# A change to a kernel

A Trainium2 kernel in raw Bass for eight cores. Each change is traced through the code before it is run; then its result is given, and at the end why.

## The inputs

From the reference program:

~~~python
D_MODEL = 1024
BATCH = 16
SEQ = 2048
DEPTH = 1
DEC_BATCH = 8
DEC_SEQ = 2048
PAST_LEN = 128
N_HEADS = 8
HEAD_DIM = 64
V_HEAD_DIM = 2 * HEAD_DIM
QK_WIDTH = 2 * N_HEADS * HEAD_DIM
V_WIDTH = N_HEADS * V_HEAD_DIM
N_FOURIER_GROUPS = 4
FOURIER_GROUP = 128
FOURIER_WIDTH = N_FOURIER_GROUPS * FOURIER_GROUP
IN_WIDTH = 2 * QK_WIDTH + V_WIDTH + FOURIER_WIDTH
N_BRANCHES = 2
D_FF = 4 * D_MODEL
ROPE_THETA = 10000.0
Q_BLOCK = 128
EPS = 1e-6
LAMBDA_STD = 0.1
kernel_name = "gated_diffattn_fnet_encoder"
def setup_inputs(seed: int = 0) -> dict:
    key = jax.random.key(seed)
    ks = jax.random.split(key, 20)
    f32 = jnp.float32
    def nrm(k, shape, scale):
        return jax.random.normal(k, shape, f32) * scale
    def gain(k, shape):
        return 1.0 + 0.02 * jax.random.normal(k, shape, f32)
    L = DEPTH
    return {
        "x_prompt": jax.random.normal(ks[0], (BATCH, SEQ, D_MODEL), f32),
        "x_sample": jax.random.normal(ks[1], (DEC_BATCH, DEC_SEQ, D_MODEL), f32),
        "g_mix": gain(ks[2], (L, D_MODEL)),
        "w_in": nrm(ks[3], (L, D_MODEL, IN_WIDTH), D_MODEL ** -0.5),
        "g_q": gain(ks[4], (L, HEAD_DIM)),
        "g_k": gain(ks[5], (L, HEAD_DIM)),
        "lam_q1": nrm(ks[6], (L, HEAD_DIM), LAMBDA_STD),
        "lam_k1": nrm(ks[7], (L, HEAD_DIM), LAMBDA_STD),
        "lam_q2": nrm(ks[8], (L, HEAD_DIM), LAMBDA_STD),
        "lam_k2": nrm(ks[9], (L, HEAD_DIM), LAMBDA_STD),
        "g_sub": gain(ks[10], (L, V_HEAD_DIM)),
        "w_attn_br": nrm(ks[11], (L, V_WIDTH, D_MODEL), V_WIDTH ** -0.5),
        "w_four_br": nrm(ks[12], (L, FOURIER_WIDTH, D_MODEL), FOURIER_WIDTH ** -0.5),
        "w_gate": nrm(ks[13], (L, D_MODEL, N_BRANCHES * D_MODEL), D_MODEL ** -0.5),
        "b_gate": nrm(ks[14], (L, N_BRANCHES * D_MODEL), 0.02),
        "w_out": nrm(ks[15], (L, D_MODEL, D_MODEL), D_MODEL ** -0.5),
        "g_mlp": gain(ks[16], (L, D_MODEL)),
        "w_up": nrm(ks[17], (L, D_MODEL, D_FF), D_MODEL ** -0.5),
        "w_down": nrm(ks[18], (L, D_FF, D_MODEL), D_FF ** -0.5),
    }
~~~

## The kernel

This version passes the check below. Parts that the changes do not touch are left out, as marked.

~~~python
import math
from contextlib import ExitStack
import numpy as np
import ml_dtypes
import concourse.bass as bass
import concourse.mybir as mybir
from concourse.bass_utils import run_bass_kernel_spmd
F32 = mybir.dt.float32
BF16 = mybir.dt.bfloat16
AF = mybir.ActivationFunctionType
ALU = mybir.AluOpType
AX = mybir.AxisListType
N_CORES = 8
SEQ = 2048
DM = 1024
NSEQ_CORE = 3
NT = SEQ // 128
NTC = SEQ // 512
EPS = 1e-6
LAMBDA_INIT = 0.8 - 0.6 * math.exp(-0.3 * 0)
ENGS = ("pe", "act", "dve", "pool", "sp")
EMBED_WAIT = True
class Instr:
    __slots__ = ("eng", "fn", "deps", "is_dma", "sem", "target", "signal")
    def __init__(self, eng, fn, is_dma=False):
        self.eng = eng
        self.fn = fn
        self.deps = []
        self.is_dma = is_dma
        self.sem = None
        self.target = 0
        self.signal = False
class Prog:
    def __init__(self, nc, stack):
        self.nc = nc
        self.stack = stack
        self.streams = {e: [] for e in ENGS}
        self.writer = {}
        self.readers = {}
        self.eng_sem = {}
        for e in ("pe", "act", "dve", "pool"):
            self.eng_sem[e] = stack.enter_context(nc.semaphore("ms_" + e))
        self.dma_sems = {}
# ... lines 44 to 59 left out
    def op(self, eng, fn, reads=(), writes=()):
        ins = Instr(eng, fn)
        self._track(ins, reads, writes)
        self.streams[eng].append(ins)
        return ins
    def dma(self, eng, fn, slot, reads=(), writes=()):
        ins = Instr(eng, fn, is_dma=True)
        if slot not in self.dma_sems:
            sem = self.stack.enter_context(self.nc.semaphore("dq%d" % len(self.dma_sems)))
            self.dma_sems[slot] = [sem, 0]
        ent = self.dma_sems[slot]
        ent[1] += 16
        ins.sem, ins.target = ent[0], ent[1]
        self._track(ins, reads, writes)
        self.streams[eng].append(ins)
        return ins
    @staticmethod
    def _needed(ins, dep, kind):
        if dep.is_dma:
            return True
        if dep.eng == ins.eng and not ins.is_dma:
            return ins.eng != "pe"
        return True
# ... lines 83 to 128 left out
CELL = 256
NPAIR = 14
O_P = 0
O_OB, O_SQ, O_RS = 28672, 29696, 30208
O_MIX = 31232
O_X1 = 35328
O_HB2 = (43520, 44544)
O_FRC = 43520
O_RL = 43520
O_H2T = 45568
O_QD = (49664, 50176)
O_KD = (50688, 52736)
O_V = (54784, 56832)
O_UT = 58880
O_OT = (75264, 79360)
O_LH, O_L1, O_L2, O_C, O_E = 83456, 84480, 85504, 86528, 87552
NRING = 4
O_RING = 88064
OVN = O_RING + NRING * 4096
P_HT, P_U, P_PREP = 0, 16384, 26624
P_X = (34816, 36864, 38912)
P_HB = (40960, 41984)
P_FR = 34816
P_QK = (43008, 45056)
P_T0, P_T1 = 43008, 50688
P_TB = 83456
P_COS, P_SIN = 54784, 75264
LAG = 2
GATE_AT = 150
NSLOT = 166
def ovc(lo, n):
    return [("ov", c) for c in range(lo // CELL, (lo + n + CELL - 1) // CELL)]
def build_program(nseq, debug=False):
    nc = bass.Bass("TRN2", target_bir_lowering=False)
    def din(name, shape, dt):
        return nc.dram_tensor(name, list(shape), dt, kind="ExternalInput").ap()
    def dscr(name, shape, dt):
        return nc.dram_tensor(name, list(shape), dt, kind="Internal").ap()
    x_d = din("x", [nseq * SEQ, DM], F32)
# ... lines 168 to 180 left out
    y_d = nc.dram_tensor("y", [nseq * SEQ, DM], F32, kind="ExternalOutput").ap()
# ... lines 182 to 185 left out
    wb_fo = dscr("wb_fo", [128, 4096], BF16)
# ... lines 187 to 193 left out
    fr_d = dscr("fr_s", [2, 128, 4, SEQ], BF16)
    with ExitStack() as st:
        P = Prog(nc, st)
        def sb(name, shape, dt):
            return st.enter_context(nc.sbuf_tensor("sb_" + name, list(shape), dt))
        pall = st.enter_context(nc.psum_tensor("pall", [128, 8, 512], F32))
# ... lines 200 to 202 left out
        sm = sb("sm", [128, 32], F32)
# ... lines 204 to 209 left out
        epsc = sm[:, 0:1]
# ... lines 211 to 213 left out
        def ovb(lo, n):
            return ov[:, lo:lo + n]
        def ovf(lo, n):
            return ov[:, lo:lo + n].bitcast(F32)
        def bank(i):
            return pall[:, i, :]
        def bres(i):
            return ("bank", i)
        def MM(out, lhsT, rhs, start, stop, reads, writes, tp=None):
            if tp is None:
                P.op("pe", lambda e: e.matmul(out, lhsT=lhsT, rhs=rhs, start=start, stop=stop), reads, writes)
            else:
                P.op("pe", lambda e: e.matmul(out, lhsT=lhsT, rhs=rhs, start=start, stop=stop, tile_position=tp), reads, writes)
        def TR(out, in_, reads, writes):
            P.op("pe", lambda e: e.transpose(out, in_, ident), reads + ["cmat"], writes)
        def ACT(out, in_, func, reads, writes, bias=None, scale=None, accum_out=None):
            kw = {}
            if bias is not None:
                kw["bias"] = bias
            if scale is not None:
                kw["scale"] = scale
            if accum_out is not None:
                kw["accum_out"] = accum_out
            P.op("act", lambda e: e.activation(out=out, in_=in_, func=func, **kw), reads, writes)
        def TT(out, in0, in1, op, reads, writes, eng="dve"):
            P.op(eng, lambda e: e.tensor_tensor(out=out, in0=in0, in1=in1, op=op), reads, writes)
        def STT(out, in0, scalar, in1, op0, op1, reads, writes, eng="dve"):
            P.op(eng, lambda e: e.scalar_tensor_tensor(out=out, in0=in0, scalar=scalar, in1=in1, op0=op0, op1=op1), reads, writes)
        def TS1(out, in0, scalar1, op0, reads, writes, eng="dve"):
            P.op(eng, lambda e: e.tensor_scalar(out=out, in0=in0, scalar1=scalar1, scalar2=None, op0=op0), reads, writes)
        def TS2(out, in0, scalar1, scalar2, op0, op1, reads, writes, eng="dve"):
            P.op(eng, lambda e: e.tensor_scalar(out=out, in0=in0, scalar1=scalar1, scalar2=scalar2, op0=op0, op1=op1), reads, writes)
        def CP(out, in_, reads, writes, eng="dve"):
            if eng == "act":
                ACT(out, in_, AF.Copy, reads, writes)
            else:
                P.op(eng, lambda e: e.tensor_copy(out=out, in_=in_), reads, writes)
        def RCP(out, in_, reads, writes):
            P.op("dve", lambda e: e.reciprocal(out=out, in_=in_), reads, writes)
        def DMA(q, out, in_, slot, reads, writes):
            P.dma(q, lambda e: e.dma_start(out=out, in_=in_), slot, reads=reads, writes=writes)
        DMA("sp", cmat[:], cmat_d, "c0", [], ["cmat"])
        DMA("sp", vecs[:], vecs_d, "c1", [], ["vecs"])
        DMA("sp", lams[:], lams_d, "c2", [], ["lams"])
        DMA("sp", nyq[:], nyq_d, "c4", [], ["nyq"])
        w_in_r = w_in_d.rearrange("(k p) n -> p k n", p=128)
        w_gate_r = w_gate_d.rearrange("(k p) n -> p k n", p=128)
        w_attn_r = w_attn_d.rearrange("(k p) n -> p k n", p=128)
        w_four_r = w_four_d.rearrange("(k p) n -> p k n", p=128)
        w_out_r = w_out_d.rearrange("(k p) n -> p k n", p=128)
        w_up_r = w_up_d.rearrange("(k p) n -> p k n", p=128)
        w_down_r = w_down_d.rearrange("(f p) n -> p f n", p=128)
        ncv = [0]
        def conv(dst, src, res, late=None):
            sl = ("cv", ncv[0])
            ncv[0] += 1
            fn = lambda: DMA("pool", dst, src, sl, [], [res])
            if late is None:
                fn()
            else:
                late.append(fn)
        late_list = []
        def conv_qk(n, after):
            hp, w = n // 2, n % 2
            d = wb_qk[hp].rearrange("p (w k n) -> p w k n", w=2, k=8)
            DMA("pool", d[:, w], w_in_r[:, :, w * 1024 + hp * 256:w * 1024 + (hp + 1) * 256], ("cvq", n), after, [("wqk", hp, w)])
        for jp in range(4):
            d = wb_g[jp].rearrange("p (w k n) -> p w k n", w=2, k=8)
            for w in range(2):
                conv(d[:, w], w_gate_r[:, :, w * 1024 + jp * 256:w * 1024 + (jp + 1) * 256], ("wg", jp, w), late_list)
        for ch in range(2):
            conv(wb_at[ch].rearrange("p (k n) -> p k n", k=8), w_attn_r[:, :, ch * 512:(ch + 1) * 512], ("wat", ch), late_list)
        conv(wb_fo.rearrange("p (k n) -> p k n", k=4), w_four_r, ("wfo",), late_list)
        for ch in range(2):
            conv(wb_out[ch].rearrange("p (k n) -> p k n", k=8), w_out_r[:, :, ch * 512:(ch + 1) * 512], ("wout", ch), late_list)
        for fg in range(8):
            conv(wb_up[fg].rearrange("p (k n) -> p k n", k=8), w_up_r[:, :, fg * 512:(fg + 1) * 512], ("wup", fg), late_list)
        for ch in range(2):
            for o in range(4):
                conv(wb_down[ch * 4 + o].rearrange("p (f n) -> p f n", f=8), w_down_r[:, o * 8:(o + 1) * 8, ch * 512:(ch + 1) * 512],
                     ("wdown", ch * 4 + o), late_list)
        for c, c0 in ((0, 2048), (2, 3072), (1, 2560)):
            conv(wb_vf[c].rearrange("p (k n) -> p k n", k=8), w_in_r[:, :, c0:c0 + 512], ("wvf", c), late_list)
        P.op("dve", lambda e: e.memset(epsc, EPS), [], ["sm_eps"])
        P.op("dve", lambda e: e.memset(lneps, math.log(EPS)), [], ["sm_lneps"])
        lt = ovf(0, 256)
        TT(lt[:, 0:64], lams[:, 0, :], lams[:, 1, :], ALU.mult, ["lams"], ovc(0, 256))
        TT(lt[:, 64:128], lams[:, 2, :], lams[:, 3, :], ALU.mult, ["lams"], ovc(0, 256))
        P.op("dve", lambda e: e.reduce_sum(out=sm[:, 4:5], in_=lt[:, 0:64], axis=AX.X), ovc(0, 256), ["sm_l0"])
        P.op("dve", lambda e: e.reduce_sum(out=sm[:, 5:6], in_=lt[:, 64:128], axis=AX.X), ovc(0, 256), ["sm_l1"])
        ACT(sm[:, 6:8], sm[:, 4:6], AF.Exp, ["sm_l0", "sm_l1"], ["sm_e"])
        TT(sm[:, 8:9], sm[:, 7:8], sm[:, 6:7], ALU.subtract, ["sm_e"], ["sm_d"])
        P.op("dve", lambda e: e.tensor_scalar_add(out=neglam, in0=sm[:, 8:9], scalar1=-LAMBDA_INIT), ["sm_d"], ["neglam"])
        P.op("dve", lambda e: e.tensor_scalar_mul(out=gsub8, in0=gsub, scalar1=1.0 - LAMBDA_INIT), ["vecs"], ["gsub8"])
        gm_bc = gm.unsqueeze(2).to_broadcast([128, 8, 128])
        gmlp_bc = gmlp.unsqueeze(2).to_broadcast([128, 8, 128])
        def rms_rstd(ss_col, rs_col, reads, tagw):
            ACT(sm[:, rs_col:rs_col + 1], sm[:, ss_col:ss_col + 1], AF.Ln, reads + ["sm_eps"], [tagw + "ln"], bias=epsc, scale=1.0 / DM)
            ACT(sm[:, rs_col:rs_col + 1], sm[:, rs_col:rs_col + 1], AF.Exp, [tagw + "ln"], [tagw], scale=-0.5)
        cur = [0]
        events = {}
        def at(slot, fn):
            assert slot >= cur[0], (slot, cur[0])
            events.setdefault(slot, []).append(fn)
        wlist = []
        windex = {}
        wrel = {}
        wnext = [0]
        def wadd(key, src, ncols, reads, q, view=None):
            windex[key] = len(wlist)
            wlist.append((src, ncols, reads, q, view))
        def wchunk_fill(s, qc):
            for ch in range(2):
                wadd((s, qc, "at", ch), wb_at[ch], 4096, [("wat", ch)], "sp")
            wadd((s, qc, "fo"), wb_fo, 4096, [("wfo",)], "sp")
            for ch in range(2):
                wadd((s, qc, "out", ch), wb_out[ch], 4096, [("wout", ch)], "sp")
            for fg in range(8):
                wadd((s, qc, "up", fg), wb_up[fg], 4096, [("wup", fg)], "sp")
            for i in range(8):
                wadd((s, qc, "down", i), wb_down[i], 4096, [("wdown", i)], "sp")
        for s in range(nseq):
            for c in (0, 2, 1):
                wadd((s, "vf", c), wb_vf[c], 4096, [("wvf", c)], "sp")
            wadd((s, "dft"), dft_d[1], 4096, [], "sp")
            for hp in range(4):
                wadd((s, "qk", hp), wb_qk[hp], 4096, [("wqk", hp, 0), ("wqk", hp, 1)], "sp")
            for qc in range(NTC):
                if qc > 0:
                    wchunk_fill(s, qc - 1)
                elif s > 0:
                    wchunk_fill(s - 1, NTC - 1)
                for jp in range(4):
                    wadd((s, qc, "g", jp), wb_g[jp], 4096, [("wg", jp, 0), ("wg", jp, 1)], "sp")
        wchunk_fill(nseq - 1, NTC - 1)
        def wissue(i):
            src, ncols, reads, q, view = wlist[i]
            if i < 3:
                return
            while any(r not in P.writer for r in reads):
                late_list.pop(0)()
            b = i % NRING
            lo = O_RING + b * 4096
            dst = ovb(lo, ncols)
            if view is not None:
                dst = dst.rearrange(view[0], **view[1])
            DMA(q, dst, src, ("ring", b, q), reads, [("ring", b)])
        def wpump():
            while wnext[0] < len(wlist):
                i = wnext[0]
                if i >= NRING and wrel.get(i - NRING, 1 << 30) > cur[0] - LAG:
                    break
                if i >= 3 and any(r not in P.writer for r in wlist[i][2]):
                    break
                wissue(i)
                wnext[0] += 1
        def wuse(key):
            i = windex[key]
            while wnext[0] <= i:
                j = wnext[0]
                assert j < NRING or (j - NRING) in wrel, (key, j)
                wissue(j)
                wnext[0] += 1
            return O_RING + (i % NRING) * 4096, [("ring", i % NRING)]
        def wdone(key):
            wrel[windex[key]] = cur[0]
        fill = [None, 0.0]
        def run_fill(credit):
            while fill[0] is not None and credit > 0:
                try:
                    c = next(fill[0])
                except StopIteration:
                    fill[0] = None
                    fill[1] = 0.0
                    return 0.0
                credit -= c
                fill[1] -= c
            return credit
        bcnt = [0]
        def nb():
            b = bcnt[0] % 8
            bcnt[0] += 1
            return b
        fcnt = [0]
        def fb():
            b = 6 + fcnt[0] % 2
            fcnt[0] += 1
            return b
        def chunk_fill(s, qc):
            r0 = s * SEQ + qc * 512
            oto = O_OT[qc % 2]
            DMA("sp", ovb(O_FRC, 2048).rearrange("p (g t) -> p g t", g=4), fr_d[s % 2, :, :, qc * 512:(qc + 1) * 512], "frc", [("frd", s % 2)], ovc(O_FRC, 2048))
            for j in range(8):
                if j % 4 == 0:
                    wlo, wr = wuse((s, qc, "at", j // 4))
                bA = fb()
                for hh in range(8):
                    MM(bank(bA), ovb(wlo + hh * 512 + (j % 4) * 128, 128), ovb(oto + hh * 512, 512), hh == 0, hh == 7,
                       ovc(oto + hh * 512, 512) + wr, [bres(bA)])
                    if hh == 3:
                        yield 4
                o_s0 = O_UT + j * 2048
                TT(ovf(o_s0, 1024), bank(bA), ovf(o_s0, 1024), ALU.mult, [bres(bA)] + ovc(o_s0, 1024), ovc(o_s0, 1024))
                if j % 4 == 3:
                    wdone((s, qc, "at", j // 4))
                yield 4
            DMA("pool", ovf(O_X1, 8192).rearrange("p (t d) -> p t d", t=4), x_d[r0:r0 + 512, :].rearrange("(t p) d -> p t d", p=128),
                "x1", [], ovc(O_X1, 8192))
            wlo, wr = wuse((s, qc, "fo"))
            for j in range(8):
                bB = fb()
                for g in range(4):
                    MM(bank(bB), ovb(wlo + g * 1024 + j * 128, 128), ovb(O_FRC + g * 512, 512), g == 0, g == 3,
                       ovc(O_FRC + g * 512, 512) + wr, [bres(bB)])
                o_s0, o_s1 = O_UT + j * 2048, O_UT + j * 2048 + 1024
                TT(ovf(o_s1, 1024), bank(bB), ovf(o_s1, 1024), ALU.mult, [bres(bB)] + ovc(o_s1, 1024), ovc(o_s1, 1024))
                TT(ovb(O_MIX + j * 512, 512), ovf(o_s0, 1024), ovf(o_s1, 1024), ALU.add, ovc(o_s0, 2048), ovc(O_MIX + j * 512, 512))
                yield 4
            wdone((s, qc, "fo"))
            def d_norm(tt):
                i = tt % 2
                xo = O_X1 + tt * 2048
                hb2 = ovb(O_HB2[i], 1024)
                c_hb2 = ovc(O_HB2[i], 1024)
                ACT(hb2, ovf(xo, 2048), AF.Square, ovc(xo, 2048), c_hb2 + [("ssy", i)], accum_out=sm[:, 14 + i:15 + i])
                rms_rstd(14 + i, 16 + i, [("ssy", i)], "rsy%d" % i)
                TS1(hb2, ovf(xo, 2048), sm[:, 16 + i:17 + i], ALU.mult, ovc(xo, 2048) + ["rsy%d" % i], c_hb2)
            def d_tr(tt):
                i = tt % 2
                hb2 = ovb(O_HB2[i], 1024)
                c_hb2 = ovc(O_HB2[i], 1024)
                b = fb()
                pt = bank(b).bitcast(BF16)
                for j in range(8):
                    TR(pt[:, j * 128:(j + 1) * 128], hb2[:, j * 128:(j + 1) * 128], c_hb2, [bres(b)])
                lo = O_H2T + tt * 1024
                TT(ovb(lo, 1024).rearrange("p (j t) -> p j t", j=8), pt.rearrange("p (j t) -> p j t", j=8), gmlp_bc, ALU.mult,
                   [bres(b), "vecs"], ovc(lo, 1024))
            wo = [wuse((s, qc, "out", ch)) for ch in range(2)]
            for tt in range(4):
                for ch in range(2):
                    wlo, wr = wo[ch]
                    b = fb()
                    for k in range(8):
                        MM(bank(b), ovb(O_MIX + k * 512 + tt * 128, 128), ovb(wlo + k * 512, 512), k == 0, k == 7,
                           ovc(O_MIX + k * 512, 512) + wr, [bres(b)])
                        if k == 3:
                            yield 4
                    xo = O_X1 + tt * 2048 + ch * 1024
                    TT(ovf(xo, 1024), bank(b), ovf(xo, 1024), ALU.add, [bres(b)] + ovc(xo, 1024), ovc(xo, 1024))
                    if tt == 3:
                        wdone((s, qc, "out", ch))
                    yield 4
                d_norm(tt)
                if tt >= 1:
                    d_tr(tt - 1)
                    yield 2
            yield 16
            d_tr(3)
            yield 6
            for fg in range(8):
                wlo, wr = wuse((s, qc, "up", fg))
                for f4 in range(4):
                    f = fg * 4 + f4
                    b = fb()
                    for k in range(8):
                        MM(bank(b), ovb(wlo + k * 512 + f4 * 128, 128),
                           ovb(O_H2T, 4096).rearrange("p (t k c) -> p t k c", t=4, k=8)[:, :, k, :], k == 0, k == 7,
                           ovc(O_H2T, 4096) + wr, [bres(b)])
                        if k == 3:
                            yield 4
                    rl = O_RL + (f % 4) * 512
                    if f % 2 == 0:
                        ACT(ovb(rl, 512), bank(b), AF.Relu, [bres(b)], ovc(rl, 512))
                    else:
                        TS1(ovb(rl, 512), bank(b), 0.0, ALU.max, [bres(b)], ovc(rl, 512))
                    TT(ovb(O_UT + f * 512, 512), ovb(rl, 512), ovb(rl, 512), ALU.mult, ovc(rl, 512), ovc(O_UT + f * 512, 512))
                    if f4 == 3:
                        wdone((s, qc, "up", fg))
                    yield 4
            for ch in range(2):
                for tt in range(4):
                    b = fb()
                    for o in range(4):
                        wlo, wr = wuse((s, qc, "down", ch * 4 + o))
                        for f8 in range(8):
                            f = o * 8 + f8
                            MM(bank(b), ovb(O_UT + f * 512 + tt * 128, 128), ovb(wlo + f8 * 512, 512), f == 0, f == 31,
                               ovc(O_UT + f * 512, 512) + wr, [bres(b)])
                            if f8 == 3:
                                yield 4
                        if tt == 3:
                            wdone((s, qc, "down", ch * 4 + o))
                        if o < 3:
                            yield 4
                    xo = O_X1 + tt * 2048 + ch * 1024
                    TT(ovf(xo, 1024), bank(b), ovf(xo, 1024), ALU.add, [bres(b)] + ovc(xo, 1024), ovc(xo, 1024))
                    yield 4
            DMA("pool", y_d[r0:r0 + 512, :].rearrange("(t p) d -> p t d", p=128),
                ovf(O_X1, 8192).rearrange("p (t d) -> p t d", t=4), "yst", ovc(O_X1, 8192), [("y", s, qc)])
        FILL_COST = 8 * 12 + 64 + 6 + 16 + 6 + 256 + 256
        def load_qk(h, qc):
            i = h % 2
            DMA("sp", ovb(O_QD[i], 512), q_d[h][:, qc * 512:(qc + 1) * 512], ("qd", i), [("qs", h)], ovc(O_QD[i], 512))
            DMA("sp", ovb(O_KD[i], 2048), k_d[h], ("kd", i), [("ks", h)], ovc(O_KD[i], 2048))
        def load_v(h):
            i = h % 2
            DMA("sp", ovb(O_V[i], 2048), v_d[h].rearrange("p k d -> p (k d)"), ("v", i), [("vs", h // 4)], ovc(O_V[i], 2048))
        B_S, B_O = 4, 5
        def slot_item(i):
            h, u = i // 18, i % 18
            if u == 4:
                return ("c", h - 1, 0) if 1 <= h <= 8 else None
            if u == 5:
                return ("m", h - 2, 0) if 2 <= h <= 8 else None
            if h >= 8:
                return None
            return ("u", h, u if u < 4 else u - 2)
        def prod(i):
            it = slot_item(i)
            if it is None:
                return
            kind, h, kt = it
            sl, bi = i % 2, h % 2
            if kind == "u":
                for m in range(2):
                    rows = slice(64 * m, 64 * m + 64)
                    MM(bank(2 * sl + m), ov[rows, O_KD[bi] + kt * 128:O_KD[bi] + (kt + 1) * 128], ov[rows, O_QD[bi]:O_QD[bi] + 512], True, True,
                       ovc(O_KD[bi] + kt * 128, 128) + ovc(O_QD[bi], 512), [bres(2 * sl + m)])
            elif kind == "c":
                for part in range(2):
                    for m, sel in ((0, sel1), (1, sel2)):
                        rows = slice(64 * m, 64 * m + 64)
                        MM(bank(2 * sl + m), sel[rows, :], ov[rows, O_LH + part * 512:O_LH + part * 512 + 512], part == 0, part == 1,
                           ovc(O_LH + part * 512, 512) + ["cmat"], [bres(2 * sl + m)])
            else:
                ms_mm(2 * sl)
        def ms_mm(b):
            MM(bank(b), onesm, ovb(O_SQ, 512), True, True, ovc(O_SQ, 512) + ["cmat"], [bres(b)])
        def ms_act(b):
            ACT(ovf(O_RS, 1024), bank(b), AF.Ln, [bres(b)], ovc(O_RS, 1024))
            ACT(ovf(O_RS, 1024), ovf(O_RS, 1024), AF.Exp, ovc(O_RS, 1024), ovc(O_RS, 1024), scale=-0.5)
        def plo(gp):
            return O_P + (gp % NPAIR) * 2048
        def cons(i, gp0):
            it = slot_item(i)
            if it is None:
                return
            kind, h, kt = it
            sl = i % 2
            if kind == "u":
                lo = plo(gp0 + 8 * h + kt // 2)
                u = kt % 2
                ACT(ovb(lo, 2048).rearrange("p (m u c) -> p m u c", m=2, u=2)[:, :, u, :], pall[:, 2 * sl:2 * sl + 2, :], AF.Exp,
                    [bres(2 * sl), bres(2 * sl + 1)], ovc(lo + u * 512, 512) + ovc(lo + 1024 + u * 512, 512), scale=0.125)
            elif kind == "c":
                ACT(ovf(O_L1, 2048).rearrange("p (m c) -> p m c", m=2), pall[:, 2 * sl:2 * sl + 2, :], AF.Ln,
                    [bres(2 * sl), bres(2 * sl + 1)], ovc(O_L1, 2048))
                TT(ovf(O_L2, 1024), ovf(O_L1, 1024), ovf(O_L2, 1024), ALU.subtract, ovc(O_L1, 2048), ovc(O_L2, 1024))
            else:
                ms_act(2 * sl)
        def sums(gp, j):
            lo = plo(gp)
            for g in range(4):
                MM(pall[32 * g:32 * g + 32, B_S, :], ones[:, 0:32], ovb(lo + g * 512, 512), j == 0, j == 7,
                   ovc(lo + g * 512, 512) + ["cmat"], [bres(B_S)], tp=(0, 32 * g))
        def cstep(step):
            if step == 0:
                CP(ovb(O_LH, 512), bank(B_S), [bres(B_S)], ovc(O_LH, 512))
                TT(ovb(O_LH + 512, 512), bank(B_S), ovb(O_LH, 512), ALU.subtract, [bres(B_S)] + ovc(O_LH, 512), ovc(O_LH + 512, 512))
            else:
                ACT(ovf(O_L2, 1024), ovf(O_L2, 1024), AF.Exp, ovc(O_L2, 1024), ovc(O_L2, 1024))
                TS1(ovb(O_C, 1024).rearrange("p (u c) -> p u c", u=2), ovf(O_L2, 1024).unsqueeze(1).to_broadcast([128, 2, 512]), neglam, ALU.mult,
                    ovc(O_L2, 1024) + ["neglam"], ovc(O_C, 1024))
                ACT(ovb(O_E, 512), ovf(O_L1, 1024), AF.Exp, ovc(O_L1, 1024) + ["sm_lneps"], ovc(O_E, 512), bias=lneps, scale=2.0)
        def comb(gp):
            lo = plo(gp)
            TT(ovb(lo + 1024, 1024), ovb(lo + 1024, 1024), ovb(O_C, 1024), ALU.mult, ovc(lo + 1024, 1024) + ovc(O_C, 1024), ovc(lo + 1024, 1024))
            TT(ovb(lo, 1024), ovb(lo, 1024), ovb(lo + 1024, 1024), ALU.add, ovc(lo, 2048), ovc(lo, 1024))
        def pv(h, gp, j):
            lo = plo(gp)
            for u in range(2):
                kt = 2 * j + u
                MM(bank(B_O), ovb(O_V[h % 2] + kt * 128, 128), ovb(lo + u * 512, 512), kt == 0, kt == 15,
                   ovc(O_V[h % 2], 2048) + ovc(lo + u * 512, 512), [bres(B_O)])
        def fin(h, qc, step):
            if step == 0:
                CP(ovf(O_OB, 1024), bank(B_O), [bres(B_O)], ovc(O_OB, 1024))
            elif step == 1:
                TT(ovf(O_RS, 1024), ovf(O_OB, 1024), ovf(O_OB, 1024), ALU.mult, ovc(O_OB, 1024), ovc(O_RS, 1024), eng="pool")
                TT(ovb(O_SQ, 512), ovf(O_RS, 1024), ovb(O_E, 512), ALU.add, ovc(O_RS, 1024) + ovc(O_E, 512), ovc(O_SQ, 512), eng="pool")
            else:
                lo = O_OT[qc % 2] + h * 512
                STT(ovb(lo, 512), ovf(O_OB, 1024), gsub8, ovf(O_RS, 1024), ALU.mult, ALU.mult,
                    ovc(O_OB, 1024) + ovc(O_RS, 1024) + ["gsub8"], ovc(lo, 512))
        gbanks = (6, 7, 0, 1, 2, 3)
        def gate_tile(s, qc, g):
            j, gi = g // 2, g % 2
            wlo, wr = wuse((s, qc, "g", j // 2))
            b = gbanks[g % 6]
            for k in range(8):
                MM(bank(b), ovb(wlo + gi * 2048 + k * 256 + (j % 2) * 128, 128),
                   ovb(O_H2T, 4096).rearrange("p (t k c) -> p t k c", t=4, k=8)[:, :, k, :], k == 0, k == 7,
                   ovc(O_H2T, 4096) + wr, [bres(b)])
            lo = O_UT + g * 1024
            ACT(ovf(lo, 1024), bank(b), AF.Sigmoid, [bres(b), "vecs"], ovc(lo, 1024), bias=bg[:, 8 * gi + j:8 * gi + j + 1], scale=1.0)
            if g % 4 == 3:
                wdone((s, qc, "g", j // 2))
        def run_events():
            for fn in events.pop(cur[0], ()):
                fn()
        pairs = [0]
        def attention(s, qc):
            base = cur[0]
            gp0 = pairs[0]
            pairs[0] += 64
            for h in range(8):
                b = base + 18 * h
                if h >= 1:
                    at(b + 5, lambda h=h: load_v(h))
                if h + 1 < 8 and h >= 1:
                    at(b, lambda h=h: load_qk(h + 1, qc))
                at(b + 20, lambda: cstep(0))
                at(b + 24, lambda: cstep(1))
                for j in range(8):
                    gp = gp0 + 8 * h + j
                    t = b + 25 + ((5 * j) // 4 if h < 7 else j)
                    at(t, lambda gp=gp: comb(gp))
                    at(t + 2, lambda h=h, gp=gp, j=j: pv(h, gp, j))
                if h < 7:
                    steps = ((0, 36), (1, 37), (2, 42))
                else:
                    steps = ((0, 35), (1, 36), (2, 42))
                    at(b + 40, lambda: (ms_mm(B_O), ms_act(B_O)))
                for stp, dt in steps:
                    at(b + dt, lambda h=h, stp=stp: fin(h, qc, stp))
            at(base + 128, lambda: DMA("sp", ovb(O_H2T, 4096), h_d[:, qc * 4096:(qc + 1) * 4096], "hc", [("hd",)], ovc(O_H2T, 4096)))
            if qc + 1 < NTC:
                at(base + 127, lambda: load_qk(0, qc + 1))
                at(base + 146, lambda: load_qk(1, qc + 1))
                at(base + 147, lambda: load_v(0))
            elif s + 1 < nseq:
                at(base + 143, lambda: (x_load(s + 1, 0), x_load(s + 1, 1)))
                at(base + 159, lambda: a0_norm(s + 1, 0))
                at(base + 162, lambda: a0_norm(s + 1, 1))
            prod(0)
            prod(1)
            credit = 0.0
            for i in range(NSLOT):
                cons(i, gp0)
                run_events()
                if i < GATE_AT:
                    if late_list and i % 11 == 0:
                        late_list.pop(0)()
                    if fill[0] is not None and i >= 4:
                        credit = run_fill(credit + fill[1] / max(1, GATE_AT - 1 - i) if i < GATE_AT - 1 else 1e9)
                else:
                    if i == GATE_AT:
                        assert fill[0] is None
                    gate_tile(s, qc, i - GATE_AT)
                if i % 2 == 1:
                    prod(i + 1)
                    prod(i + 2)
                    it = slot_item(i - 3) if i >= 3 else None
                    if it is not None and it[0] == "u" and it[2] == 14:
                        for j in range(8):
                            sums(gp0 + 8 * it[1] + j, j)
                wpump()
                cur[0] += 1
        def x_at(s, t):
            return 49664 + t * 2048 if s > 0 and t < 2 else P_X[t % 3]
        def hb_at(s, t):
            return (53760, 43520)[t] if s > 0 and t < 2 else P_HB[t % 2]
        def x_load(s, t):
            lo = x_at(s, t)
            DMA("sp", ovf(lo, 2048), x_d[s * SEQ + t * 128:s * SEQ + (t + 1) * 128, :], ("xa", lo), [], ovc(lo, 2048))
        def a0_norm(s, t):
            i = t % 2
            lo, hl = x_at(s, t), hb_at(s, t)
            xa, c_xa = ovf(lo, 2048), ovc(lo, 2048)
            hb, c_hb = ovb(hl, 1024), ovc(hl, 1024)
            ACT(hb, xa, AF.Square, c_xa, c_hb + [("ssx", i)], accum_out=sm[:, 10 + i:11 + i])
            rms_rstd(10 + i, 12 + i, [("ssx", i)], "rsx%d" % i)
            TS1(hb, xa, sm[:, 12 + i:13 + i], ALU.mult, c_xa + ["rsx%d" % i], c_hb)
        def prep(s):
            def rope_load():
                DMA("sp", ovf(P_COS, 4096), rope_d[:, 0, :], "cos", [], ovc(P_COS, 4096))
                DMA("sp", ovf(P_SIN, 4096), rope_d[:, 1, :], "sin", [], ovc(P_SIN, 4096))
            def a0_tr(t):
                hl = hb_at(s, t)
                hb, c_hb = ovb(hl, 1024), ovc(hl, 1024)
                b = nb()
                pt = bank(b).bitcast(BF16)
                for j in range(8):
                    TR(pt[:, j * 128:(j + 1) * 128], hb[:, j * 128:(j + 1) * 128], c_hb, [bres(b)])
                lo = P_HT + t * 1024
                TT(ovb(lo, 1024).rearrange("p (j t) -> p j t", j=8), pt.rearrange("p (j t) -> p j t", j=8), gm_bc, ALU.mult,
                   [bres(b), "vecs"], ovc(lo, 1024))
            def u_at(a, tau):
                return P_U + a * 2048 + tau * 512
            def fold(t, b):
# ... lines 715 to 719 left out
                elif seg == 2:
                    lo = u_at(2, tau)
                    TT(ovb(lo, 512), ovf(t0, 1024), bank(b), ALU.subtract, [bres(b)] + ovc(t0, 1024), ovc(lo, 512))
                    TT(ovf(t0, 1024), ovf(t0, 1024), bank(b), ALU.add, [bres(b)] + ovc(t0, 1024), ovc(t0, 1024))
                else:
                    l0, l2, l3, l4 = u_at(0, tau), u_at(1, tau), u_at(3, tau), u_at(4, tau)
                    TT(ovb(l3, 512), ovf(t1, 1024), bank(b), ALU.subtract, [bres(b)] + ovc(t1, 1024), ovc(l3, 512))
                    TT(ovf(t1, 1024), ovf(t1, 1024), bank(b), ALU.add, [bres(b)] + ovc(t1, 1024), ovc(t1, 1024))
                    TS1(ovb(l4, 512), ovb(l3, 512), -1.0, ALU.mult, ovc(l3, 512), ovc(l4, 512))
                    TT(ovb(l0, 512), ovf(t0, 1024), ovf(t1, 1024), ALU.add, ovc(t0, 1024) + ovc(t1, 1024), ovc(l0, 512))
                    TT(ovb(l2, 512), ovf(t0, 1024), ovf(t1, 1024), ALU.subtract, ovc(t0, 1024) + ovc(t1, 1024), ovc(l2, 512), eng="pool")
            def proj(t, c):
                wlo, wr = wuse((s, "vf", c))
                if s == 0:
                    i = windex[(s, "vf", c)]
# ... lines 735 to 745 left out
            def v_store(t, c):
                tg = t // 4
                buf = P_PREP + (2 * c + tg % 2) * 2048
                DMA("sp", v_d[4 * c:4 * c + 4].rearrange("h p k d -> p h k d")[:, :, tg * 4:tg * 4 + 4, :].rearrange("p h k d -> p h (k d)"),
                    ovb(buf, 2048).rearrange("p (h x) -> p h x", h=4), ("vst", c, tg % 2), ovc(buf, 2048), [("vs", c)])
            def w_first(i, c0):
                for hf in range(2):
                    l2 = O_UT + (i % 2) * 8192 + hf * 4096
                    DMA("sp", ovf(l2, 4096).rearrange("p (k n) -> p k n", k=4), w_in_r[:, 4 * hf:4 * hf + 4, c0:c0 + 512], ("wf", i % 2, hf), [], ovc(l2, 4096))
            def w_conv(i):
                for hf in range(2):
                    l2 = O_UT + (i % 2) * 8192 + hf * 4096
                    r2 = O_RING + i * 4096 + hf * 2048
                    CP(ovb(r2, 2048), ovf(l2, 4096), ovc(l2, 4096), [("ringh", i, hf)], eng="act" if hf else "dve")
# ... lines 760 to 776 left out
            def vdone(t):
                if t % 4 == 3:
                    v_store(t, 0)
                    v_store(t, 1)
                    DMA("sp", h_d[:, (t // 4) * 4096:(t // 4 + 1) * 4096], ovb(P_HT + (t // 4) * 4096, 4096), ("hst", t // 4),
                        ovc(P_HT + (t // 4) * 4096, 4096), [("hd",)])
# ... lines 783 to 823 left out
            O_YC, O_YS, O_WS = 47104, 47616, 48128
            frT = ovb(P_FR, 8192).rearrange("p (g t) -> p g t", g=4)
            def frc(g, lo, n):
                return ovc(P_FR + g * 2048 + lo, n)
            def dft_gen():
# ... lines 829 to 888 left out
            PB = P_PREP
# ... lines 890 to 893 left out
            NU = 64
            def cosT(tc):
                return ovf(P_COS + tc * 1024, 1024), ovc(P_COS + tc * 1024, 1024)
            def sinT(tc):
                return ovf(P_SIN + tc * 1024, 1024), ovc(P_SIN + tc * 1024, 1024)
# ... lines 899 to 909 left out
            def stB(n):
                o_sq = o_sq_[n % 2]
                ACT(ovb(o_sq, 512), bank(bz_[n]), AF.Square, [bres(bz_[n])], ovc(o_sq, 512))
            def stC(n):
                o_sq = o_sq_[n % 2]
                bs = 3
                bs_[n] = bs
                MM(bank(bs), blk, ovb(o_sq, 512), True, True, ovc(o_sq, 512) + ["cmat"], [bres(bs)])
            def stD(n):
                o_rs = o_rs_[n % 4]
                ACT(ovf(o_rs, 1024), bank(bs_[n]), AF.Ln, [bres(bs_[n]), "sm_eps"], ovc(o_rs, 1024), bias=epsc, scale=1.0)
                ACT(ovf(o_rs, 1024), ovf(o_rs, 1024), AF.Exp, ovc(o_rs, 1024), ovc(o_rs, 1024), scale=-0.5)
            def stE(n):
                gvec = gq if (n // 4) % 2 == 0 else gk
                o_rs, o_xn = o_rs_[n % 4], o_xn_[n % 2]
                STT(ovb(o_xn, 512), bank(bz_[n]), gvec, ovf(o_rs, 1024), ALU.mult, ALU.mult,
                    [bres(bz_[n]), "vecs"] + ovc(o_rs, 1024), ovc(o_xn, 512))
                o_t1 = o_t1_[n % 2]
                ca, cr = cosT(n % 4)
                TT(ovf(o_t1, 1024), ovb(o_xn, 512), ca, ALU.mult, ovc(o_xn, 512) + cr, ovc(o_t1, 1024), eng="pool")
            def stF(n):
                o_xn = o_xn_[n % 2]
                br = 4 + n % 2
                br_[n] = br
                MM(bank(br), rotm, ovb(o_xn, 512), True, True, ovc(o_xn, 512) + ["cmat"], [bres(br)])
            def stG(n):
                tc = n % 4
                dst = P_QK[(n // 4) % 2] + tc * 512
                o_rs, o_xn, o_t1 = o_rs_[n % 4], o_xn_[n % 2], o_t1_[n % 2]
                sa, sr = sinT(tc)
                TT(ovf(o_rs, 1024), bank(br_[n]), sa, ALU.mult, [bres(br_[n])] + sr, ovc(o_rs, 1024))
                TT(ovb(dst, 256), ovf(o_t1, 512), ovf(o_rs, 512), ALU.add, ovc(o_t1, 1024) + ovc(o_rs, 1024), ovc(dst, 512))
                TT(ovb(dst + 256, 256), ovf(o_t1 + 512, 512), ovf(o_rs + 512, 512), ALU.add,
                   ovc(o_t1, 1024) + ovc(o_rs, 1024), ovc(dst, 512), eng="pool")
            def qk_store(n):
                h, which = n // 8, (n // 4) % 2
                i = (n // 4) % 2
                dd, nm = (q_d, "qs") if which == 0 else (k_d, "ks")
                DMA("sp", dd[h], ovb(P_QK[i], 2048), ("qkst", i), ovc(P_QK[i], 2048), [(nm, h)])
            dft = dft_gen()
            dcr = 0.0
            for tau in range(NU + 3):
                dcr += 2.6
                while dft is not None and dcr > 0:
                    c = next(dft, None)
                    if c is None:
                        dft = None
                    else:
# ... lines 958 to 970 left out
                if 0 <= tau - 1 < NU:
                    stE(tau - 1)
                if tau >= 3 and (tau - 3) % 4 == 3:
                    qk_store(tau - 3)
                if s == 0 and tau % 8 == 0 and tau < 32:
                    conv_qk(4 + tau // 8, ovc(P_PREP, 256))
                elif s == 0 and late_list and tau % 6 == 3:
                    late_list.pop(0)()
                if tau == 28:
                    load_qk(0, 0)
                if tau == 36:
                    load_qk(1, 0)
                wpump()
                cur[0] += 1
            assert dft is None
        for s in range(nseq):
            prep(s)
            for qc in range(NTC):
                if qc == 0:
                    load_v(0)
                attention(s, qc)
                if qc + 1 == NTC:
                    while events:
                        run_events()
                        cur[0] += 1
                fill[0] = chunk_fill(s, qc)
                fill[1] = float(FILL_COST)
        while fill[0] is not None:
            run_events()
            run_fill(8.0)
            wpump()
            cur[0] += 1
        assert not events and wnext[0] == len(wlist)
        yres = [("y", s, tc) for s in range(nseq) for tc in range(NTC)]
        P.op("sp", lambda e: None, yres, [])
        P.op("pool", lambda e: None, yres, [])
        P.emit()
    return nc
# ... lines 1009 to 1038 left out
    tp = np.arange(512, dtype=np.int64)
    def table(ks, fn):
        a2 = 2.0 * np.pi * ((tp[:, None] * ks[None, :]) % SEQ).astype(np.float64) / SEQ
        m = (fn(a2) / np.sqrt(float(SEQ))).astype(bf)
        return m.reshape(4, 128, len(ks)).transpose(1, 0, 2).reshape(128, 4 * len(ks))
# ... lines 1044 to 1052 left out
_CACHE = {}
def _run(xs, weights, nseq, debug=False):
# ... lines 1055 to 1066 left out
    vecs[:, 32] = np.tile(g_q, 2)
    vecs[:, 33] = np.tile(g_k, 2)
# ... lines 1069 to 1096 left out
~~~

## The check

Each version is built for the chip and then run in the instruction-level simulator with its race detector on. The run must end, and the outputs must be finite and agree with the reference within bounds. A version can fail by a data race, a semaphore race, a deadlock, NaN or inf, wrong values, a read of memory that it has not written, or a refusal by the build. The simulator fills memory that was never written with NaN and refuses most reads of bytes that still belong to an earlier tile. The race detector takes semaphore waits and drains, with what follows from them, as order. Queue order serves between TensorE's matmuls and transposes, except in the row-tile case below; on another engine it does not order a compute instruction's write after an earlier compute instruction's read, whatever the distance. It also counts as data races, when nothing orders them, two engines on one PSUM bank and 32-partition quadrant, reads included; two matmuls from different row tiles of one tiling mode into one bank and quadrant; and two Pool instructions in which different Q7 cores both read or both write the same 16 partitions, the cores being counted from each operand's start partition. A wait on an engine's compute instruction covers its earlier compute instructions. Most reads of SBUF or PSUM bytes last written under another tensor's name are refused, padding included.

## Change 1, to the kernel above

~~~diff
--- before.py
+++ after.py
@@ -281,9 +281,9 @@
             d = wb_g[jp].rearrange("p (w k n) -> p w k n", w=2, k=8)
             for w in range(2):
                 conv(d[:, w], w_gate_r[:, :, w * 1024 + jp * 256:w * 1024 + (jp + 1) * 256], ("wg", jp, w), late_list)
+        conv(wb_fo.rearrange("p (k n) -> p k n", k=4), w_four_r, ("wfo",), late_list)
         for ch in range(2):
             conv(wb_at[ch].rearrange("p (k n) -> p k n", k=8), w_attn_r[:, :, ch * 512:(ch + 1) * 512], ("wat", ch), late_list)
-        conv(wb_fo.rearrange("p (k n) -> p k n", k=4), w_four_r, ("wfo",), late_list)
         for ch in range(2):
             conv(wb_out[ch].rearrange("p (k n) -> p k n", k=8), w_out_r[:, :, ch * 512:(ch + 1) * 512], ("wout", ch), late_list)
         for fg in range(8):
@@ -308,7 +308,7 @@
         gm_bc = gm.unsqueeze(2).to_broadcast([128, 8, 128])
         gmlp_bc = gmlp.unsqueeze(2).to_broadcast([128, 8, 128])
         def rms_rstd(ss_col, rs_col, reads, tagw):
-            ACT(sm[:, rs_col:rs_col + 1], sm[:, ss_col:ss_col + 1], AF.Ln, reads + ["sm_eps"], [tagw + "ln"], bias=epsc, scale=1.0 / DM)
+            ACT(sm[:, rs_col:rs_col + 1], sm[:, ss_col:ss_col + 1], AF.Ln, reads + ["sm_eps"], [tagw + "ln", tagw], bias=epsc, scale=1.0 / DM)
             ACT(sm[:, rs_col:rs_col + 1], sm[:, rs_col:rs_col + 1], AF.Exp, [tagw + "ln"], [tagw], scale=-0.5)
         cur = [0]
         events = {}
@@ -323,9 +323,9 @@
             windex[key] = len(wlist)
             wlist.append((src, ncols, reads, q, view))
         def wchunk_fill(s, qc):
+            wadd((s, qc, "fo"), wb_fo, 4096, [("wfo",)], "sp")
             for ch in range(2):
                 wadd((s, qc, "at", ch), wb_at[ch], 4096, [("wat", ch)], "sp")
-            wadd((s, qc, "fo"), wb_fo, 4096, [("wfo",)], "sp")
             for ch in range(2):
                 wadd((s, qc, "out", ch), wb_out[ch], 4096, [("wout", ch)], "sp")
             for fg in range(8):
@@ -399,10 +399,25 @@
             b = 6 + fcnt[0] % 2
             fcnt[0] += 1
             return b
+        def frc_at(qc):
+            return O_FRC if qc < NTC - 1 else 47104
+        def frc_load(s, qc):
+            lo = frc_at(qc)
+            DMA("sp", ovb(lo, 2048).rearrange("p (g t) -> p g t", g=4), fr_d[s % 2, :, :, qc * 512:(qc + 1) * 512], "frc", [("frd", s % 2)], ovc(lo, 2048))
         def chunk_fill(s, qc):
             r0 = s * SEQ + qc * 512
             oto = O_OT[qc % 2]
-            DMA("sp", ovb(O_FRC, 2048).rearrange("p (g t) -> p g t", g=4), fr_d[s % 2, :, :, qc * 512:(qc + 1) * 512], "frc", [("frd", s % 2)], ovc(O_FRC, 2048))
+            fo_in = frc_at(qc)
+            wlo, wr = wuse((s, qc, "fo"))
+            for j in range(8):
+                bB = fb()
+                for g in range(4):
+                    MM(bank(bB), ovb(wlo + g * 1024 + j * 128, 128), ovb(fo_in + g * 512, 512), g == 0, g == 3,
+                       ovc(fo_in + g * 512, 512) + wr, [bres(bB)])
+                o_s1 = O_UT + j * 2048 + 1024
+                TT(ovf(o_s1, 1024), bank(bB), ovf(o_s1, 1024), ALU.mult, [bres(bB)] + ovc(o_s1, 1024), ovc(o_s1, 1024))
+                yield 4
+            wdone((s, qc, "fo"))
             for j in range(8):
                 if j % 4 == 0:
                     wlo, wr = wuse((s, qc, "at", j // 4))
@@ -412,24 +427,15 @@
                        ovc(oto + hh * 512, 512) + wr, [bres(bA)])
                     if hh == 3:
                         yield 4
-                o_s0 = O_UT + j * 2048
+                o_s0, o_s1 = O_UT + j * 2048, O_UT + j * 2048 + 1024
                 TT(ovf(o_s0, 1024), bank(bA), ovf(o_s0, 1024), ALU.mult, [bres(bA)] + ovc(o_s0, 1024), ovc(o_s0, 1024))
+                TT(ovb(O_MIX + j * 512, 512), ovf(o_s0, 1024), ovf(o_s1, 1024), ALU.add, ovc(o_s0, 2048), ovc(O_MIX + j * 512, 512))
                 if j % 4 == 3:
                     wdone((s, qc, "at", j // 4))
                 yield 4
-            DMA("pool", ovf(O_X1, 8192).rearrange("p (t d) -> p t d", t=4), x_d[r0:r0 + 512, :].rearrange("(t p) d -> p t d", p=128),
-                "x1", [], ovc(O_X1, 8192))
-            wlo, wr = wuse((s, qc, "fo"))
-            for j in range(8):
-                bB = fb()
-                for g in range(4):
-                    MM(bank(bB), ovb(wlo + g * 1024 + j * 128, 128), ovb(O_FRC + g * 512, 512), g == 0, g == 3,
-                       ovc(O_FRC + g * 512, 512) + wr, [bres(bB)])
-                o_s0, o_s1 = O_UT + j * 2048, O_UT + j * 2048 + 1024
-                TT(ovf(o_s1, 1024), bank(bB), ovf(o_s1, 1024), ALU.mult, [bres(bB)] + ovc(o_s1, 1024), ovc(o_s1, 1024))
-                TT(ovb(O_MIX + j * 512, 512), ovf(o_s0, 1024), ovf(o_s1, 1024), ALU.add, ovc(o_s0, 2048), ovc(O_MIX + j * 512, 512))
-                yield 4
-            wdone((s, qc, "fo"))
+                if j == 0:
+                    DMA("pool", ovf(O_X1, 8192).rearrange("p (t d) -> p t d", t=4), x_d[r0:r0 + 512, :].rearrange("(t p) d -> p t d", p=128),
+                        "x1", [], ovc(O_X1, 8192))
             def d_norm(tt):
                 i = tt % 2
                 xo = O_X1 + tt * 2048
@@ -492,23 +498,24 @@
                         wdone((s, qc, "up", fg))
                     yield 4
             for ch in range(2):
-                for tt in range(4):
-                    b = fb()
+                for tp in range(2):
+                    bs = (fb(), fb())
                     for o in range(4):
                         wlo, wr = wuse((s, qc, "down", ch * 4 + o))
-                        for f8 in range(8):
-                            f = o * 8 + f8
-                            MM(bank(b), ovb(O_UT + f * 512 + tt * 128, 128), ovb(wlo + f8 * 512, 512), f == 0, f == 31,
-                               ovc(O_UT + f * 512, 512) + wr, [bres(b)])
-                            if f8 == 3:
-                                yield 4
-                        if tt == 3:
-                            wdone((s, qc, "down", ch * 4 + o))
-                        if o < 3:
+                        for t2 in range(2):
+                            tt = 2 * tp + t2
+                            for f8 in range(8):
+                                f = o * 8 + f8
+                                MM(bank(bs[t2]), ovb(O_UT + f * 512 + tt * 128, 128), ovb(wlo + f8 * 512, 512), f == 0, f == 31,
+                                   ovc(O_UT + f * 512, 512) + wr, [bres(bs[t2])])
+                                if f8 == 3:
+                                    yield 4
+                            if o == 3:
+                                xo = O_X1 + tt * 2048 + ch * 1024
+                                TT(ovf(xo, 1024), bank(bs[t2]), ovf(xo, 1024), ALU.add, [bres(bs[t2])] + ovc(xo, 1024), ovc(xo, 1024))
+                            if t2 == 1 and tp == 1:
+                                wdone((s, qc, "down", ch * 4 + o))
                             yield 4
-                    xo = O_X1 + tt * 2048 + ch * 1024
-                    TT(ovf(xo, 1024), bank(b), ovf(xo, 1024), ALU.add, [bres(b)] + ovc(xo, 1024), ovc(xo, 1024))
-                    yield 4
             DMA("pool", y_d[r0:r0 + 512, :].rearrange("(t p) d -> p t d", p=128),
                 ovf(O_X1, 8192).rearrange("p (t d) -> p t d", t=4), "yst", ovc(O_X1, 8192), [("y", s, qc)])
         FILL_COST = 8 * 12 + 64 + 6 + 16 + 6 + 256 + 256
@@ -606,11 +613,11 @@
                 lo = O_OT[qc % 2] + h * 512
                 STT(ovb(lo, 512), ovf(O_OB, 1024), gsub8, ovf(O_RS, 1024), ALU.mult, ALU.mult,
                     ovc(O_OB, 1024) + ovc(O_RS, 1024) + ["gsub8"], ovc(lo, 512))
-        gbanks = (6, 7, 0, 1, 2, 3)
+        gbanks = (6, 7, 4)
         def gate_tile(s, qc, g):
             j, gi = g // 2, g % 2
             wlo, wr = wuse((s, qc, "g", j // 2))
-            b = gbanks[g % 6]
+            b = gbanks[g % 3]
             for k in range(8):
                 MM(bank(b), ovb(wlo + gi * 2048 + k * 256 + (j % 2) * 128, 128),
                    ovb(O_H2T, 4096).rearrange("p (t k c) -> p t k c", t=4, k=8)[:, :, k, :], k == 0, k == 7,
@@ -654,10 +661,15 @@
                 at(base + 147, lambda: load_v(0))
             elif s + 1 < nseq:
                 at(base + 143, lambda: (x_load(s + 1, 0), x_load(s + 1, 1)))
-                at(base + 159, lambda: a0_norm(s + 1, 0))
-                at(base + 162, lambda: a0_norm(s + 1, 1))
-            prod(0)
-            prod(1)
+                at(base + 158, lambda: (a0_sq(s + 1, 0), a0_sq(s + 1, 1)))
+                at(base + 162, lambda: (a0_rs(s + 1, 0), a0_rs(s + 1, 1)))
+            if qc == 0:
+                prod(0)
+                prod(1)
+            if qc + 1 < NTC:
+                at(base + 152, lambda: frc_load(s, qc))
+                at(base + 160, lambda: (prod(0), prod(1)))
+            at(base + GATE_AT, lambda: ACT(sm[:, 18:19], epsc, AF.Sigmoid, ["sm_eps"], ["sm_t"]))
             credit = 0.0
             for i in range(NSLOT):
                 cons(i, gp0)
@@ -665,12 +677,14 @@
                 if i < GATE_AT:
                     if late_list and i % 11 == 0:
                         late_list.pop(0)()
-                    if fill[0] is not None and i >= 4:
+                    if fill[0] is not None:
                         credit = run_fill(credit + fill[1] / max(1, GATE_AT - 1 - i) if i < GATE_AT - 1 else 1e9)
                 else:
                     if i == GATE_AT:
                         assert fill[0] is None
                     gate_tile(s, qc, i - GATE_AT)
+                    if i == NSLOT - 1:
+                        ACT(sm[:, 18:19], epsc, AF.Exp, ["sm_eps"], ["sm_t"])
                 if i % 2 == 1:
                     prod(i + 1)
                     prod(i + 2)
@@ -687,12 +701,18 @@
         def x_load(s, t):
             lo = x_at(s, t)
             DMA("sp", ovf(lo, 2048), x_d[s * SEQ + t * 128:s * SEQ + (t + 1) * 128, :], ("xa", lo), [], ovc(lo, 2048))
+        def a0_sq(s, t):
+            i = t % 2
+            lo, hl = x_at(s, t), hb_at(s, t)
+            ACT(ovb(hl, 1024), ovf(lo, 2048), AF.Square, ovc(lo, 2048), ovc(hl, 1024) + [("ssx", i)], accum_out=sm[:, 10 + i:11 + i])
         def a0_norm(s, t):
+            a0_sq(s, t)
+            a0_rs(s, t)
+        def a0_rs(s, t):
             i = t % 2
             lo, hl = x_at(s, t), hb_at(s, t)
             xa, c_xa = ovf(lo, 2048), ovc(lo, 2048)
             hb, c_hb = ovb(hl, 1024), ovc(hl, 1024)
-            ACT(hb, xa, AF.Square, c_xa, c_hb + [("ssx", i)], accum_out=sm[:, 10 + i:11 + i])
             rms_rstd(10 + i, 12 + i, [("ssx", i)], "rsx%d" % i)
             TS1(hb, xa, sm[:, 12 + i:13 + i], ALU.mult, c_xa + ["rsx%d" % i], c_hb)
         def prep(s):
@@ -983,6 +1003,8 @@
                 wpump()
                 cur[0] += 1
             assert dft is None
+            if s > 0:
+                frc_load(s - 1, NTC - 1)
         for s in range(nseq):
             prep(s)
             for qc in range(NTC):
@@ -993,6 +1015,8 @@
                     while events:
                         run_events()
                         cur[0] += 1
+                    if s + 1 == nseq:
+                        frc_load(s, qc)
                 fill[0] = chunk_fill(s, qc)
                 fill[1] = float(FILL_COST)
         while fill[0] is not None:
~~~

### Trace

1. Hunks in order.
 - `late_list`: `wfo` conversion moved before `wat`.
 - `rms_rstd`: the Ln also writes `tagw`.
 - `wchunk_fill`: `fo` queued before `at`.
 - New `frc_at`/`frc_load`: destination 43520, or 47104 for qc 3. The load leaves `chunk_fill`.
 - `chunk_fill`: fo loop first, then at loop with the O_MIX add; x1 load after at j=0.
 - Down loop: two token tiles per pass, banks `bs = (fb(), fb())`.
 - `gbanks`: (6, 7, 4).
 - `attention`: a0 split at 158/162; `prod(0)`, `prod(1)` at base+160; `frc_load` at 152; dummy activations into sm column 18; fill from i=0.
 - `a0_norm` split into `a0_sq` and `a0_rs`.
 - `frc_load` at the end of prep for s>0, and after the last attention.

2. Weight ring. Does the new use order match the list? The queue is g0..g3, fo, at0, at1, out0, out1, up0. The use is fo, at0, at1, then both outs. `wuse` asserts `(j - NRING) in wrel`: fo needs g0 and at0 needs g1, both released when the gates end. out0 needs g3's successor by four places, namely: fo index n, at0 n+1, at1 n+2, out0 n+3, so out0 needs n-1 = g3 and out1 needs n = fo. fo is released by `wdone((s, qc, "fo"))` after its loop. up0 needs at0, released at j=3. For the fill of (s-1,3), the four entries before fo are the qk entries of prep(s), used before attention starts. All asserts hold. With late conversions, `wissue` pops `late_list` until the key has a writer, whatever the order.

3. Down ring. Tiles o=0..3 are used at tp=0 and again at tp=1; release only when `t2 == 1 and tp == 1`. down4 needs down0, released in the tp=1 pass of ch 0, before ch 1 asks. Four tiles in four slots stay valid.

4. Down banks. bs holds 6 and 7, two groups open in different banks. The Trainium skill's page on PSUM puts the start flag's clearing on one bank and the written quadrants, so group 6 does not disturb group 7. Attention work interleaved at the yields uses banks 0–5. Each bank gets f=0 start through f=31 stop, then its TT at o=3; the next pass's first write depends on that TT by `bres`.

5. Fill cost: fo 8·4 = 32, at 8·8 = 64, sum 96 = 8·12. Down is 2·2·4·2·8 = 256. The total 700 is unchanged, and i=149 flushes with 1e9, so `assert fill[0] is None` at 150 holds.

6. Fill now starts at i=0. Does at read OT for head 7 before it is written? `fin(7, qc, 2)` is at 126+42 = 168, slot 2 of the next attention. Credit is 700/149 ≈ 4.7 per slot; the 32 of fo are spent only around i=6. The first at matmul is therefore emitted after slot 2, and its read of `ovc(oto + hh*512, 512)` finds that writer. After qc 3 the events are drained first.

7. Arithmetic in the fill. s1 (gate 2j+1) is multiplied by fo, s0 (gate 2j) by at, and the add reads `ovc(o_s0, 2048)`, covering both. The same formula results. up overwrites O_UT only after all MIX adds.

8. Fourier input, qc 0..2: loaded at 152 into 43520..45568. The previous fill, whose RL and HB2 share those cells, ended at 149. O_H2T starts at 45568, so gate tiles are untouched. a0's `hb_at` 43520 is written only at the end of qc 3, when no frc is held there. Chunk (s,qc) is then read in attention(s,qc+1), before HB2 writes.

9. Fourier input, qc 3: 47104..49152 lies inside O_H2T (45568..49664). In the last sequence the load is emitted after all 16 gate tiles, whose reads carry `ovc(O_H2T, 4096)`. For earlier sequences it is emitted after prep's dft, at the end of prep(s+1); O_YC and its neighbours in these cells are finished. P_QK ends at 45056+2048 = 47104, just below. The next writer is `d_tr`, after fo, or the h load at 128; both follow the fo reads by cells. fr_d index (s-1)%2 differs from the one prep(s) writes.

10. Semaphore "frc" is shared by loads with different destinations, so WAW no longer orders 2→3 or 3→0. Can two be in flight? Load 3 waits on later users of 47104: PE gate matmuls in the last sequence, or dft activity after attention 3. Those follow on PE the fo(2) matmuls that waited for load 2; the given check says a wait on an engine's compute instruction covers its earlier compute instructions. dft's own lines are partly left out, but its products come from matmuls. Load 0 of the next sequence goes to 43520, last written by RL values from up matmuls, later on PE than fo(3). Loads 0→1→2 share cells. The increments are ordered.

11. Early `prod(0)`, `prod(1)` at 160. Operands: QD[0] and KD[0], reloaded at 127 for qc+1; head 6's last prod came before. Banks 0–3: the c item is slot 148 (banks 0,1), the m item 149 (bank 2). Slots 160–167 give None from `slot_item` (166: h=9, u=4). Gates no longer touch banks 0–3, fill uses 6 and 7, so scores survive until cons(0) and cons(1). `if qc == 0` issues them only for the first chunk; qc 1..3 get them from events. No chunk misses or repeats them. Row halves write separate banks.

12. Gate bank 4. Tile g=2 is slot 152. Head 7's sums are emitted at i=145 and `cstep(0)` reads bank 4 at 146. The gate matmul depends on those reads by `bres(4)`. g=14 is bank 4 at slot 164; the next sums come at i=19, after its Sigmoid. pv is on bank 5 and stays separate.

13. Ln writing `tagw` also: the Ln overwrites the rs column that a prior TS1 reads under `tagw`; the extra key makes that WAR explicit. Exp still reads the Ln's key. In a0, both squares at 158 have separate columns 10/11 and hb cells; x loads were at 143. hb 43520 is free after 149.

14. Dummy activations write sm column 18; printed users are 0, 4–8, 10–17. The columns of neglam, lneps and gsub8 are in omitted lines; nothing printed puts them at 18. epsc is written under `sm_eps`, and ScalarE may read and write SBUF.

15. x1 load now follows at j=0. Its WAR against the y store, or P_FR readers after a prep, is carried by `ovc(O_X1, 8192)`. MIX ends at 35328 where X1 starts. Every dependency points to an earlier emitted instruction, so the Pool queue waiting on the y store forms no cycle. Is a name undefined at call time? `a0_sq`, `frc_load` and `prod` are all bound in `build_program` before attention runs.

16. Weighing: no fault followed from the printed lines. The riskiest access is the load into 47104 inside O_H2T on a shared semaphore, closed by the `ovc(lo, 2048)` write against the gate and dft users. Next is the early score write, closed by gates leaving banks 0–3. The forecast is a pass; the residual doubt lies in omitted sm columns and omitted prep lines.

Verdict before the run: it passes the check (chance of passing: 86 in 100).

### Result

The version passed the check. It also gave the right result on a Trainium2 chip.

## Why change 1 passed

A near version failed with a data race:

~~~text
RaceCondition: Single-core race (core 0)
WRITE(sb_sm) without proper synchronization with prior op READ(sb_sm) which is DVE instruction #1293, but this WRITE is only synchronized with DVE instructions through #1292.
Prior Instruction I-28911 : DVE TensorScalarPtr wait:S[ms_act]>=1121 out=[dt.bfloat16@sb_ov_set+53760:[[104448, 128], [1, 1024]]] in=[dt.float32@sb_ov_set+24832:[[52224, 128], [1, 1024]], dt.float32@sb_sm_set+12:[[32, 128], [1, 1]]] op0=AluOpType.mult reverse0=False op1=AluOpType.bypass reverse1=False apply_transpose=False is_tensor_scalar_addr=False is_scalar_tensor_tensor=False is_tensor_tensor_scan=False negate_second_output=False  update:S[ms_dve]++1
[cut]
~~~

From that version to this one:

~~~diff
--- before.py
+++ after.py
@@ -309,5 +309,5 @@
         gmlp_bc = gmlp.unsqueeze(2).to_broadcast([128, 8, 128])
         def rms_rstd(ss_col, rs_col, reads, tagw):
-            ACT(sm[:, rs_col:rs_col + 1], sm[:, ss_col:ss_col + 1], AF.Ln, reads + ["sm_eps"], [tagw + "ln"], bias=epsc, scale=1.0 / DM)
+            ACT(sm[:, rs_col:rs_col + 1], sm[:, ss_col:ss_col + 1], AF.Ln, reads + ["sm_eps"], [tagw + "ln", tagw], bias=epsc, scale=1.0 / DM)
             ACT(sm[:, rs_col:rs_col + 1], sm[:, rs_col:rs_col + 1], AF.Exp, [tagw + "ln"], [tagw], scale=-0.5)
         cur = [0]
~~~

The weak place is the `sm` column that `rms_rstd` reuses. Its Ln overwrites column 12 for every even tile, while `TS1` on DVE reads that column under `"rsx0"`. The near version's Ln wrote only `tagw + "ln"`. Nothing therefore tied it to the reader; only the following Exp wrote `tagw`.

The message's reader is that `TS1`: `sb_sm_set+12`, input at fp32 offset 24832 (49664 in bf16 units) and output 53760, which are `x_at` and `hb_at` for s > 0, t = 0. The writer is cut off; likely it is the Ln of tile 2 in prep. Tile 2's Square writes `P_HB[0]`, 40960, so the hb cells give no order either.

In the passing kernel `a0_norm(s + 1, 0)` stood at 159, before the DVE copy of `fin(7, qc, 0)` at 161. The Pool products at 162 wait for that copy, and `ms_act(B_O)` at 166 waits for Pool, so ScalarE already covered the reader. The change moves the read to `a0_rs` at 162, just behind the copy. Likely the copy is #1292 and the reader #1293, which fits "only synchronized with DVE instructions through #1292".

Writing `[tagw + "ln", tagw]` makes Ln wait for the reader. The deciding rule, that a wait on an engine's compute instruction covers its earlier compute instructions, not later ones, comes from the check; the missing instruction comes from the message.

The trace in hindsight. Step 13 decided it: "the extra key makes that WAR explicit" names the Ln write, the `TS1` read and the key. It did not notice that moving the reader from 159 to 162 puts it behind the copy at 161 and removes the old accidental order, nor that tile 2 uses another hb buffer. Step 16 then ranked the 47104 load and the early scores as riskiest and left this one out.

The counts recompute: 96 and 256 within 700, about 4.7 per slot, slots 146, 152 and 164. Step 14 rested on left-out `sm` columns; steps 9 and 10 rested in part on left-out prep and `dft_gen` lines. The pass settles those doubts for this version in the simulator, and the chip run gave the right result too.

To carry over. When a change moves a reader of a reused scratch column to a later slot, check that the next write of the column, including an intermediate one such as Ln before Exp, declares the key the reader uses. An order that came through another engine's wait may cover only instructions issued before the new place.
